# A change to a kernel

A Trainium2 kernel in Tile. Each change is traced through the code before it is run; then its result is given, and at the end why.

## The inputs

From the reference program:

~~~python
D_MODEL = 1024
BATCH = 1
SEQ = 2048
DEPTH = 2
DEC_BATCH = 1
DEC_SEQ = 512
PAST_LEN = 128
GLA_HEADS = 4
GLA_DK = 128
GLA_DV = 128
GLA_KW = GLA_HEADS * GLA_DK
GLA_WIDTH = GLA_HEADS * GLA_DV
GLA_RANK = 16
GLA_TAU = 16.0
GLA_CHUNK = 64
SWA_HEADS = 8
SWA_KV_HEADS = 2
SWA_GROUP = SWA_HEADS // SWA_KV_HEADS
SWA_HD = 64
SWA_WIDTH = SWA_HEADS * SWA_HD
SWA_KVW = SWA_KV_HEADS * SWA_HD
WINDOW = 128
BLOCK = 128
REL_BUCKETS = 32
REL_MAX_DIST = 128
CONV_WIDTH = D_MODEL
CONV_K = 3
DN_ALPHA = (2 * DEPTH) ** 0.25
DN_BETA = (8 * DEPTH) ** -0.25
LN_EPS = 1e-5
NORM_EPS = 1e-6
N_EVEN = (DEPTH + 1) // 2
N_ODD = DEPTH // 2
EVEN_SPLITS = (GLA_KW, GLA_KW, GLA_WIDTH, GLA_WIDTH, 2 * GLA_RANK, SWA_WIDTH, SWA_KVW, SWA_KVW, SWA_WIDTH)
EVEN_IN = sum(EVEN_SPLITS)
EVEN_MIX = GLA_WIDTH + SWA_WIDTH
ODD_IN = 4 * CONV_WIDTH
kernel_name = "hybrid_gla_swa_shortconv_encoder"
_drawn_inputs = setup_inputs
def setup_inputs(seed: int = 0) -> dict:
    key = jax.random.key(seed)
    ks = jax.random.split(key, 20)
    nrm = lambda k, shape, s: jax.random.normal(k, shape, jnp.float32) * s
    return {
        "x_prompt": nrm(ks[0], (BATCH, SEQ, D_MODEL), 1.0),
        "x_sample": nrm(ks[1], (DEC_BATCH, DEC_SEQ, D_MODEL), 1.0),
        "w_in_even": nrm(ks[2], (N_EVEN, D_MODEL, EVEN_IN), D_MODEL ** -0.5),
        "gla_w_up_fwd": nrm(ks[3], (N_EVEN, GLA_RANK, GLA_KW), GLA_RANK ** -0.5),
        "gla_b_fwd": nrm(ks[4], (N_EVEN, GLA_KW), 0.01),
        "gla_w_up_bwd": nrm(ks[5], (N_EVEN, GLA_RANK, GLA_KW), GLA_RANK ** -0.5),
        "gla_b_bwd": nrm(ks[6], (N_EVEN, GLA_KW), 0.01),
        "gla_norm_g": 1.0 + nrm(ks[7], (N_EVEN, GLA_DV), 0.01),
        "swa_sink": nrm(ks[8], (N_EVEN, SWA_HEADS), 0.5),
        "rel_bias": nrm(ks[9], (REL_BUCKETS, SWA_HEADS), 0.5),
        "w_out_even": nrm(ks[10], (N_EVEN, EVEN_MIX, D_MODEL), EVEN_MIX ** -0.5 * DN_BETA),
        "w_in_odd": nrm(ks[11], (N_ODD, D_MODEL, ODD_IN), D_MODEL ** -0.5),
        "conv_w": nrm(ks[12], (N_ODD, CONV_K, CONV_WIDTH), CONV_K ** -0.5),
        "w_out_odd": nrm(ks[13], (N_ODD, CONV_WIDTH, D_MODEL), CONV_WIDTH ** -0.5 * DN_BETA),
        "ln_g": 1.0 + nrm(ks[14], (DEPTH, D_MODEL), 0.01),
        "ln_b": nrm(ks[15], (DEPTH, D_MODEL), 0.01),
    }
def setup_inputs(seed=0):
    import zlib
    import numpy as np
    out = dict(_drawn_inputs(seed))
    spreads = {}
    factors = {'gla_w_up_fwd': 4.976,
     'gla_b_fwd': 26.457,
     'gla_w_up_bwd': 4.897,
     'gla_b_bwd': 24.829,
     'gla_norm_g': 27.114,
     'swa_sink': 64.0,
     'rel_bias': 7.166,
     'ln_g': 3.842,
     'ln_b': 3.696}
    for name, (base, spread) in spreads.items():
        noise = np.random.default_rng([zlib.crc32(name.encode()), seed]).standard_normal(out[name].shape)
        drawn = base * np.exp(spread * noise) if base else spread * noise
        out[name] = jnp.asarray(drawn.astype(out[name].dtype))
    for name, factor in factors.items():
        out[name] = (out[name] * factor).astype(out[name].dtype)
    return out
~~~

## The kernel

This version passes the check below. Parts that the changes do not touch are left out, as marked.

~~~python
import math
import numpy as np
import concourse.bass as bass
import concourse.bacc as bacc
import concourse.tile as tile
from concourse import mybir
from concourse.bass_utils import run_bass_kernel_spmd
F32 = mybir.dt.float32
F32R = mybir.dt.float32r
I32 = mybir.dt.int32
AF = mybir.ActivationFunctionType
ALU = mybir.AluOpType
# ... lines 13 to 31 left out
    qa, ka, va, za, gd, qb, kb, vb, zb = np.split(w, np.cumsum([512, 512, 512, 512, 32, 512, 128, 128]), axis=1)
    zbp = zb.reshape(D, 2, 4, 64).transpose(0, 2, 1, 3).reshape(D, 512)
    ch = np.concatenate([ka, qa, kb, qb, za, zbp], 1)
# ... lines 35 to 50 left out
    od = np.stack([m.reshape(8, 128, 8, 128).transpose(2, 1, 0, 3) for m in (z, cg, h, bg)], 1)
# ... lines 52 to 85 left out
class Model:
# ... lines 87 to 89 left out
        self.written, self.used, self.free, self.rings = {}, {}, {}, {}
        self.last = 0.0
        self.by, self.dram, self.held = {}, set(), set()
        self.pool, self.fresh, self.late = [], set(), []
# ... lines 94 to 98 left out
    def spare(self, tag, bufs):
        ring = self.rings.get(tag, [])
        return bufs - len([n for n in ring if n in self.held])
    def place(self, homes):
        best = None
        for home in homes:
            if self.spare(*home[1:]) > 0:
                n = self.next_free(*home[1:])
                at = 0.0 if n is None else self.idle(n)
                if best is None or at < best[0]:
                    best = (at, home)
        return best
# ... lines 111 to 113 left out
        at = max(self.written.get(name, (0.0, ""))[0], self.used.get(name, 0.0))
        for when, _, names in self.late:
# ... lines 116 to 142 left out
    def behind(self, at, op, outs, ins):
# ... lines 144 to 146 left out
        for a, b in reversed(self.pool):
            if a <= at < b:
                return b
# ... lines 150 to 166 stand in the diff
            self.bus = max(self.bus, at + 0.45) + size / 280e3
            end = max(at + 3.6, self.bus + 1.8)
        else:
            cost, more = self.cost(engine, op, outs, ins)
            if engine == "vector":
# ... lines 172 to 174 left out
            c[engine] = at + cost
            end = at + cost + more
            if engine != "tensor":
                self.last = max(self.last, end)
# ... lines 179 to 189 stand in the diff
        self.model, self.name, self.engine = model, name, engine
    def __getattr__(self, op):
        f = getattr(self.engine, op)
# ... lines 193 to 213 left out
        self.model = model
        self.n = 0
        self.done = {}
        self.side = []
        self.late = model.late
# ... lines 219 to 221 left out
    def mark(self, key, dt=0.0):
        self.done[key] = self.t + dt
    def add(self, gen, ready=0.0, first=False, rank=2):
        self.side.append([self.t + ready, self.n, gen, None, 0 if first else rank])
        self.n += 1
    def defer(self, fn, *tiles):
        self.late.append((self.model.when(tiles), fn, {t.tensor.name for t in tiles}))
# ... lines 229 to 231 left out
        now, keep = [], []
        for one in self.late:
            (now if everything or name in one[2] or (name is None and one[0] <= self.t) else keep).append(one)
        self.late = self.model.late = keep
        for one in now:
            one[1]()
    def force(self, *tiles):
        for t in tiles:
            while any(t.tensor.name in one[2] for one in self.late):
                self.flush(name=t.tensor.name)
# ... lines 242 to 249 left out
        self.model.last = 0.0
# ... lines 251 to 276 left out
        while key not in self.done:
# ... lines 278 to 303 left out
class Trunk:
    def __init__(self, tc, nc, I, y_out, ctx):
        self.model = Model()
        self.nc = Engines(nc, self.model)
        self.tc, self.I, self.y_out = tc, I, y_out
        self.flow = Flow(self.model)
        P = lambda name, bufs, **k: ctx.enter_context(tc.tile_pool(name=name, bufs=bufs, **k))
# ... lines 311 to 313 left out
        self.yp = P("yp", 4)
# ... lines 315 to 320 left out
        self.q_s = dr("q_s", (NC, 128, 512))
        self.k_s = dr("k_s", (NC, 128, 512))
        self.d_s = dr("d_s", (NC, 128, 2, 512))
# ... lines 324 to 326 left out
        self.qb_s = dr("qb_s", (NC, 128, 8, 128))
        self.kb_s = dr("kb_s", (2, 128, 2, T))
# ... lines 329 to 337 left out
        self.od_s = dr("od_s", (NG, 128, 8, 512))
        self.up = None
# ... lines 340 to 346 stand in the diff
        self.jobs, self.raws, self.cooking, self.cooked, self.coming = [], [], [], [], []
        self.large = [(self.yp, "y", 4)]
        self.half = [(self.md, "pr", 3)]
        self.mids = [(self.md, "md", 8)]
        self.spots = []
        self.model.dram = {x.tensor.name for x in list(vars(self).values()) + list(I.values()) if isinstance(x, bass.AP)}
    def new(self, pool, shape, dt, tag, bufs, hold=False):
        old = self.model.next_free(tag, bufs)
        while old is not None and any(old in one[2] for one in self.flow.late):
            self.flow.flush(name=old)
        t = pool.tile(list(shape), dt, tag=tag, name=tag, bufs=bufs)
        self.model.alloc(tag, old, t)
        if hold:
            self.model.held.add(t.tensor.name)
        return t
    def drop(self, *tiles):
        self.model.held -= {t.tensor.name for t in tiles}
# ... lines 364 to 375 left out
    def m2(self, shape=(128, 512), dt=F32, hold=False):
        return self.take(self.mids, shape, dt, hold)
    def e(self, shape, tag, dt=F32, bufs=1):
        return self.new(self.e2, shape, dt, tag, bufs)
    def sm(self, shape, tag, dt=F32):
        return self.new(self.small, shape, dt, tag, 2)
# ... lines 382 to 384 left out
    def take(self, homes, shape, dt=F32, hold=True):
        pool, tag, bufs = self.model.place(homes)[1]
        return self.new(pool, shape, dt, tag, bufs, hold)
# ... lines 388 to 397 left out
        todo = [1]
# ... lines 399 to 406 left out
    def cook(self):
        if not self.raws:
            if self.coming:
                self.coming[0]()
            else:
                self.fetch()
        if self.raws:
            raw, n = self.raws.pop(0)
            hi = self.new(self.wp, (128, 1024), F32R, "wh", 3, True)[:, :n]
            self.nc.scalar.copy(hi, raw)
            self.cooking.append((raw, hi, n))
# ... lines 418 to 427 left out
    def weight(self):
        self.cook_low()
        return self.cooked.pop(0)
    def split(self, raw, hi, lo):
# ... lines 432 to 459 stand in the diff
                for k, c in ks:
                    nc.tensor.matmul(p, xh(k), wh[:, c], start=(k == 0), stop=False)
                    nc.tensor.matmul(p, xl(k), wh[:, c], start=False, stop=False)
                    yield
            def low(xh, p):
                for k, c in ks:
                    nc.tensor.matmul(p, xh(k), wl[:, c], start=False, stop=(k == 7))
# ... lines 467 to 492 left out
        nc.scalar.activation(out, out, AF.Exp, scale=-1.0)
        nc.scalar.activation(out, out, AF.Ln, bias=1.0)
        def rest():
            nc.vector.scalar_tensor_tensor(out, z, 0.0, out, op0=ALU.min, op1=ALU.subtract)
            self.flow.defer(then, tile, z)
# ... lines 498 to 500 left out
        def rest():
            nc.scalar.activation(out, out, AF.Exp)
            self.flow.defer(product, tile, z)
# ... lines 504 to 513 left out
        nc.scalar.activation(out, var, AF.Ln, scale=scale, bias=eps)
        nc.scalar.activation(out, out, AF.Exp, scale=-0.5)
# ... lines 516 to 523 left out
        self.ident = load("ident", (128, 128))
# ... lines 525 to 530 left out
        self.one = c.tile([128, 1], F32, name="one")
        nc.vector.memset(self.one[:], 1.0)
    def make_up(self):
        nc, I = self.nc, self.I
        self.up = up = self.new(self.yp, (128, 2, 512), F32R, "y", 4, True)
        raw = self.e((128, 2, 512), "KK")
        low = self.e((128, 2, 512), "QQ")
        hi = self.e((128, 2, 512), "tA", F32R)
# ... lines 539 to 552 left out
    def load_up(self):
        self.up = self.new(self.yp, (128, 2, 512), F32R, "y", 4, True)
        self.nc.sync.dma_start(self.up[:].bitcast(F32), self.up_s)
    def setup_late(self):
        nc, c, I = self.nc, self.const, self.I
# ... lines 558 to 572 left out
        nc, I, c = self.nc, self.I, self.const
# ... lines 574 to 600 left out
    def st(self, hold=False):
        return self.new(self.stp, (128, 4, 512), F32R, "st", 8, hold)
    def release(self, key):
        self.drop(*self.owned.pop(key, ()))
    def cells(self, n, dt=F32R, three=False):
        out = []
        m = 3 if three else 1
        homes = [h for h in self.spots if (h[1] == "P") == three]
# ... lines 609 to 617 left out
    def let_go(self, cells):
        for t, i in cells:
            n = t.tensor.name
# ... lines 621 to 627 stand in the diff
        hi, lo = [], []
        self.x[key] = ((lambda k: hi[k]), (lambda k: lo[k]))
        own = self.owned[key] = []
        raws = []
        eager, homes = homes is not None, homes or self.half
        todo = list(range(8))
        def get():
            while todo and self.model.place(homes) and (not raws or eager or (
                    len(raws) < 6 and self.free_at(homes) <= self.flow.t and (
                    len(raws) < deep or self.model.bus <= self.flow.t + 1.0))):
# ... lines 638 to 656 stand in the diff
            r = raws.pop(0)
            if fix:
                nc.vector.tensor_copy(r[:, 511:512], self.fix[:, k:k + 1])
# ... lines 660 to 668 stand in the diff
                if k == 7:
                    self.flow.force(tiles[0])
            else:
# ... lines 672 to 678 stand in the diff
        for gate in gates:
            yield gate
        hi, lo = [], []
        self.x[key] = ((lambda k: hi[k // 4][:, k % 4]), (lambda k: lo[k // 4][:, k % 4]))
        own = self.owned[key] = []
        jobs = [(hf, t) for hf in range(2) for t in range(4)]
        raws = []
        todo = list(jobs)
        def get():
            while todo and (not raws or (len(raws) < 6 and self.free_at(self.half) <= self.flow.t
                                         and self.model.bus <= self.flow.t + 1.0)):
                hf, t = todo.pop(0)
                r = (4 * g + t) * 128
                y = self.take(self.half, (128, 512))
                nc.sync.dma_start(y[:], self.x1_s[r:r + 128, hf * 512:hf * 512 + 512])
                raws.append(y)
        for hf, t in jobs:
# ... lines 696 to 701 stand in the diff
            y = raws.pop(0)
            yield from self.bank()
            pt = self.pw((128, 4, 128), hold=True)
            for k in range(4):
                nc.tensor.transpose(pt[:, k], y[:, k * 128:k * 128 + 128], self.ident[:])
# ... lines 707 to 715 left out
    def prep_pair(self, p, gates, late):
        nc, flow = self.nc, self.flow
        for gate in gates:
            yield gate
        a, b = 2 * p, 2 * p + 1
        hi, lo = {}, {}
        X = self.pairs[p] = (hi, lo)
        hi[1], lo[1], hi[7] = (self.big_cells() for _ in range(3))
        cs = self.cells(12, three=True)
        lo[7], hi[6], lo[6] = cs[:4], cs[4:8], cs[8:]
        raw = {5: self.big_cells(F32), **{n: self.cells(4, F32) for n in (2, 4, 3)}}
        at = lambda c: c[0][:, c[1]]
        f32 = lambda c: at(c).bitcast(F32)
        todo, raws = [k + 4 * i for k in range(4) for i in range(2)], []
        def get():
            while todo and (len(raws) < 2 or (len(raws) < 4 and self.free_at(self.mids) <= flow.t
                                              and self.model.bus <= flow.t + 1.0)):
                k = todo.pop(0)
                x = self.take(self.mids, (128, 4, 128))
                nc.sync.dma_start(x[:], self.x1_s[512 * a:512 * a + 512, k * 128:k * 128 + 128]
                                  .rearrange("(t p) c -> p t c", p=128))
                raws.append(x)
        get()
        yield "normed_%d" % b
        ys = self.kept[b]
# ... lines 741 to 789 left out
        for n in (5, 2, 4, 3):
            hi[n] = self.big_cells() if n != 3 else self.cells(4)
            lo[n] = self.big_cells() if n in (5, 2) else self.cells(4) if n == 4 else []
            for k in range(4):
# ... lines 794 to 797 left out
                def low(h=h, l=l, r=r):
                    sub(nc.vector, l, at(r), h.bitcast(F32))
                    self.let_go([r])
                flow.defer(low, hi[n][k][0])
                yield []
# ... lines 803 to 832 stand in the diff
            flow.defer(lambda: (nc.sync.dma_start(self.v_s[4 * g + t, :, :336], v[:, :336]), left("gla_in")), v)
        def put_r(t, p):
            r = self.m2()
            nc.vector.tensor_copy(r[:, :176], p[:, :176])
            nc.vector.tensor_copy(gd[:, t], p[:, 304:336])
# ... lines 838 to 840 left out
            def rest():
                nc.vector.tensor_tensor(mk(r, 320, [[64, 2], [1, 64]]), pv, hi, op=ALU.subtract)
                flow.defer(store, r)
            def store():
                nc.sync.dma_start(self.v_s[4 * g + t, :, 336:], r[:, :176])
# ... lines 846 to 934 stand in the diff
        T1 = self.e((128, 2, 512), "tA")
        nc.sync.dma_start(q[:], self.q_s[c])
        nc.sync.dma_start(T1[:], self.d_s[c])
# ... lines 938 to 973 left out
                def copy():
                    km = kms[2 * s] = self.e((128, 512), "km", bufs=2)
                    kd = km[:].rearrange("p (b two s) -> p b two s", two=2, s=2 * s)
                    nc.scalar.copy(kd, mk(K, 0, [[4 * s, 128 // s], [512 + 2 * s, 2], [1, 2 * s]]))
# ... lines 978 to 1036 left out
        end = tots[128]
        A = self.e((128, 4, 128), "A")
# ... lines 1039 to 1097 left out
    def along_load(self, c, first, last):
        nc = self.nc
        X = self.e((128, 2, 512), ("tA", "QQ")[c % 2])
# ... lines 1101 to 1103 left out
        if c % 2:
            M = None if last else self.e((128, 512), "v")[:]
# ... lines 1106 to 1115 left out
        X, M, ga = ld
# ... lines 1117 to 1153 left out
        def store():
            nc.sync.dma_start(self.mix_s[c // 4, 0, :, :, t:t + 128], heads(ga))
            if c % 4 == 3:
                self.flow.mark("gla%d" % (c // 4), 4.0)
# ... lines 1158 to 1208 left out
    def span(self, c):
        c0, c1 = self.seq(c // 4)
        return (1 if c == c0 else 0), (2 if c == c1 - 1 else 3)
    def swa_front(self):
        nc = self.nc
# ... lines 1214 to 1220 stand in the diff
                return None
            key = (lambda c: c) if "done_e1_0" in done else (lambda c: (-(c // 4), c))
            return min(can, key=key)
        c = None
        while left:
# ... lines 1226 to 1278 left out
    def swa_back(self):
# ... lines 1280 to 1288 left out
        for n in range(40):
            while not self.blocks:
                yield 1.0
# ... lines 1292 to 1297 stand in the diff
                yield 0.3
            yield from self.bank()
            po = self.pw(hold=True)
# ... lines 1301 to 1337 left out
            def store(c=c, t=t, gb=gb):
                nc.sync.dma_start(self.mix_s[c // 4, 1, :, :, t:t + 128], gb[:])
                self.flow.mark("swa_%d" % c, 4.0)
            self.flow.defer(store, gb)
            V = gb = o = None
        self.drop(*self.bias)
        self.large.append((self.e2, "Q", 1))
# ... lines 1345 to 1351 stand in the diff
        for hf in range(2):
            nc.vector.bn_stats(st[:, hf], y[:, hf * 512:hf * 512 + 512])
        mv = self.sm((128, 2), "mv")
        nc.vector.bn_aggr(mv[:], st[:].rearrange("p a b -> p (a b)"))
        self.rstd(mv[:, 1:2], mv[:, 1:2], 1.0, self.eps[:, 0:1])
        yield
        nc.vector.scalar_tensor_tensor(y[:], y[:], mv[:, 0:1], g[:], op0=ALU.subtract, op1=ALU.mult)
        nc.vector.scalar_tensor_tensor(y[:], y[:], mv[:, 1:2], b[:], op0=ALU.mult, op1=ALU.add)
        def store():
# ... lines 1361 to 1366 stand in the diff
        yield
# ... lines 1368 to 1378 stand in the diff
            for gate in gates:
                yield gate
            homes = self.large
            for i, r in enumerate(rows):
                if key == "x1_0" and "swa_all" in self.flow.done:
                    homes = [(self.e2, "P", 4)]
                stage = "start_o%s%s" % ("e" if key[0] == "x" else "o", key[-1])
# ... lines 1386 to 1393 left out
    def end_weights(self):
        nc = self.nc
        yield "start_oo2"
        cs = self.cells(12, three=True) + self.cells(4)
        self.last_w = wh, wl = [[t[:, i] for t, i in x] for x in (cs[:8], cs[8:])]
        for kc in range(4):
# ... lines 1400 to 1415 left out
    def out_ln(self, W, stage, rows, dst, key, end=False):
# ... lines 1417 to 1420 left out
        tiles = [((lambda k, t=t: mh(k)[:, t * 128:t * 128 + 128]), (lambda k, t=t: ml(k)[:, t * 128:t * 128 + 128]))
                 for t in range(4)]
        ys = self.ys[key]
        def half(hf, i, p):
            y = ys[i]
            c = slice(hf * 512, hf * 512 + 512)
            nc.vector.scalar_tensor_tensor(y[:, c], y[:, c], ALPHA, p, op0=ALU.mult, op1=ALU.add)
        def first(i, p):
# ... lines 1429 to 1437 stand in the diff
            self.flow.add(self.norms(ys, rows, dst, key), 0.0, True)
            return
        yield "end_weights"
        wh, wl = self.last_w
        for i, ((xh, xl), r) in enumerate(zip(tiles, rows)):
# ... lines 1443 to 1452 left out
    def out_even(self, g):
        yield from self.out_ln(self.I["w_oe"], "oe%d" % g, range(4 * g, 4 * g + 4), self.x1_s, "x1_%d" % g)
    def out_odd(self, g):
        yield from self.out_ln(self.I["w_oo"], "oo%d" % g, range(4 * g, 4 * g + 4), self.y_out, "y_%d" % g, g == 3)
    def odd_one(self, cts):
        nc, flow = self.nc, self.flow
        yield "odd4"
        fh, fl = self.x["odd4"]
        for ct in cts:
# ... lines 1462 to 1474 left out
            def mix(tt=tt, cv=cv, cw=cw):
                nc.scalar.activation(cv[:], tt[:], AF.Copy, scale=cw(1))
                flow.defer(taps, cv)
# ... lines 1478 to 1484 left out
            flow.force(sz, cv)
            nc.vector.tensor_tensor(sz[:], pb[:], sz[:], op=ALU.mult)
            nc.vector.tensor_tensor(sz[:], sz[:], cv[:], op=ALU.mult)
            self.drop(cv)
# ... lines 1489 to 1496 stand in the diff
            self.release("odd4")
            flow.mark("end_odd4")
    def pair_order(self):
        return [(n, i) for n in range(16) for i in (1, 6, 7, 5, 2, 4, 3)]
    def pair_weights(self, p):
        nc, flow = self.nc, self.flow
        yield "units%d" % p
        ready, raws, sums = [(self.wp, "wh", 3), (self.wp, "wl", 2)], {}, {}
        homes = [(self.wp, "ws", 2)]
        def get(n):
            if n > 15:
                return True
            got = raws.setdefault(n, [])
            while len(got) < 2 and self.free_at(homes + self.large) <= flow.t:
                r = self.take(homes + self.large, (128, 1024))
                nc.sync.dma_start(r[:], self.I["w_od"][n // 2, ((1, 2), (0, 3))[n % 2][len(got)]]
                                  .rearrange("p k c -> p (k c)"))
                got.append(r)
            return len(got) == 2
        def low(w, src, key, done):
            for o in (0, 256):
                nc.gpsimd.tensor_tensor(w[:, 1, o:o + 256], src[:, o:o + 256], w[:, 0, o:o + 256].bitcast(F32),
                                        op=ALU.subtract)
            self.wblocks[key] = w
            flow.mark("wb_%d_%d_%d" % key)
            self.drop(*done)
# ... lines 1523 to 1561 left out
        for _ in range(2):
# ... lines 1563 to 1565 left out
        for _ in range(2):
# ... lines 1567 to 1574 left out
    def odd_pair(self, p):
        nc, flow = self.nc, self.flow
        hi, lo = self.pairs[p]
        gate = {1: "pair%d" % p, 2: "pair%d_2" % p, 5: "pair%d_5" % p, 4: "pair%d_4" % p, 3: "pair%d_3" % p}
        at = lambda c: c[0][:, c[1]]
# ... lines 1580 to 1585 left out
        add = lambda o, x, y: nc.vector.tensor_tensor(o, x, y, op=ALU.add)
# ... lines 1587 to 1674 left out
                    def store():
                        nc.sync.dma_start(self.od_s[2 * p:2 * p + 2, :, ct].rearrange("g p t -> p g t"),
                                          s[:].rearrange("p (g t) -> p g t", g=2))
                        self.drop(s)
                        if ct == 7:
                            flow.mark("od%d" % (2 * p), 4.0)
                            flow.mark("od%d" % (2 * p + 1), 4.0)
# ... lines 1682 to 1684 left out
        after = {1: after1, 6: after6, 7: after7, 5: after5, 2: after2, 4: after4, 3: after3}
        for n, i in self.pair_order():
# ... lines 1687 to 1710 left out
            if n == 15:
                self.let_go(hi[i] + lo[i])
                if i == 6:
                    flow.mark("free_pair%d" % p)
            yield
    def run(self):
# ... lines 1717 to 1728 stand in the diff
                self.jobs += self.jobs_out(I["w_oo"])[:4 if g == 3 else 8]
            elif what == "one":
                self.jobs += [j for ct in g for j in self.jobs_odd()[4 * ct:4 * ct + 4]]
            else:
                self.jobs.append("units%d" % g)
        mixed = lambda g: ["gla%d" % g] + ["swa_%d" % c for c in range(4 * g, 4 * g + 4)]
        od = lambda g: (lambda k: self.od_s[g, :, k])
# ... lines 1736 to 1740 left out
        first = self.prep("e1_4", begin, [], self.half + self.mids + [(self.e2, "pth", 2)])
        next(first)
        self.setup()
        for n, _ in enumerate(first):
            if n in (0, 6):
                self.cook()
                self.cook_low()
# ... lines 1748 to 1766 stand in the diff
        flow.add(self.prep("oo3", od(3), ["start_oo2"], deep=3), 0.0, True)
# ... lines 1768 to 1778 stand in the diff
                plan.append(("y_%d" % g, [gate], list(range(4 * g, 4 * g + 4)), self.x1_s))
        flow.add(self.residuals(plan), 0.0, True)
        flow.add(self.gla_stream(), rank=1)
        flow.add(self.swa_front())
# ... lines 1783 to 1789 stand in the diff
    from contextlib import ExitStack
    I = {n: nc.dram_tensor("in_" + n, a.shape, mybir.dt.from_np(a.dtype), kind="ExternalInput").ap()
# ... lines 1792 to 1807 left out
~~~

## The check

Each version is built for the chip and then run in the instruction-level simulator with its race detector on. The run must end, and the outputs must be finite and agree with the reference within bounds. A version can fail by a data race, a semaphore race, a deadlock, NaN or inf, wrong values, a read of memory that it has not written, or a refusal by the build. The simulator fills memory that was never written with NaN and refuses most reads of bytes that still belong to an earlier tile. Tile gives a tile its slot at its first write; tiles of one tag take their slots in the order in which the code first writes them, while other ready work may be reordered; a deadlock over slots is found when the kernel is built.

## Change 1, to the kernel above

~~~diff
--- before.py
+++ after.py
@@ -150,17 +150,25 @@
             if b <= at:
                 break
         return at
+    def parts(self, x):
+        n = x.tensor.name
+        if not n.startswith("st_"):
+            return (n,)
+        a = x.offset % 2048
+        b = a + sum(s * (m - 1) for s, m in list(x.ap)[1:])
+        return tuple((n, i) for i in range(a // 512, b // 512 + 1))
     def note(self, engine, op, outs, ins):
         c = self.clock
         at = c[engine]
         for x in outs + ins:
-            n = x.tensor.name
-            w, by = self.written.get(n, (0.0, ""))
-            if by != engine:
-                at = max(at, w)
-            at = max(at, self.free.get(n, 0.0))
+            for n in self.parts(x):
+                w, by = self.written.get(n, (0.0, ""))
+                if by != engine:
+                    at = max(at, w)
+            at = max(at, self.free.get(x.tensor.name, 0.0))
         for x in outs:
-            at = max(at, self.used.get(x.tensor.name, 0.0) if self.by.get(x.tensor.name) != engine else 0.0)
+            for n in self.parts(x):
+                at = max(at, self.used.get(n, 0.0) if self.by.get(n) != engine else 0.0)
         if engine == "sync":
             c[engine] = at + 0.45
             size = max(x.partition_size() * x.free_size() for x in outs) * 4
@@ -179,11 +187,13 @@
         for x in outs:
             self.fresh.discard(x.tensor.name)
             if x.tensor.name not in self.dram:
-                self.written[x.tensor.name] = (end, engine)
+                for n in {x.tensor.name, *self.parts(x)}:
+                    self.written[n] = (end, engine)
         for x in ins:
             if x.tensor.name not in self.dram:
-                self.used[x.tensor.name] = max(end, self.used.get(x.tensor.name, 0.0))
-                self.by[x.tensor.name] = engine
+                for n in {x.tensor.name, *self.parts(x)}:
+                    self.used[n] = max(end, self.used.get(n, 0.0))
+                    self.by[n] = engine
         return end
 class Noted:
     def __init__(self, model, name, engine):
@@ -340,7 +350,7 @@
         self.bst = None
         self.blocks = []
         self.x, self.owned, self.refs, self.pairs, self.wblocks = {}, {}, {}, {}, {}
-        self.kept = {}
+        self.kept, self.gd, self.G, self.left = {}, {}, {}, {}
         self.sf = None
         self.normed = None
         self.ys = {"%s_%d" % (k, g): [] for k in ("x1", "y") for g in range(NG)}
@@ -432,28 +442,33 @@
         nc = self.nc
         nc.scalar.copy(hi, raw)
         nc.vector.tensor_tensor(lo, raw, hi.bitcast(F32), op=ALU.subtract)
-    def dense_ch(self, xh, xl):
+    def dense_ch(self, xh, xl, w=None, last=True):
         nc = self.nc
-        wh, wl = self.weight()
+        wh, wl = w or self.weight()
         p = self.pd()
         for k in range(8):
             c = slice(k * 128, k * 128 + 128)
             nc.tensor.matmul(p[:], wh[:, c], xh(k), start=(k == 0), stop=False)
             nc.tensor.matmul(p[:], wh[:, c], xl(k), start=False, stop=False)
             yield
-        self.drop(wh)
-        self.cook()
+        if last:
+            self.drop(wh)
+            self.cook()
         for k in range(8):
             c = slice(k * 128, k * 128 + 128)
             nc.tensor.matmul(p[:], wl[:, c], xh(k), start=False, stop=(k == 7))
             if k % 2 and k < 7:
                 yield
-        self.drop(wl)
+        if last:
+            self.drop(wl)
         return p
-    def dense_tok(self, n, tiles, put):
+    def dense_tok(self, n, tiles, put, key):
         nc = self.nc
         out = []
         for kc in range(4):
+            for k in (2 * kc, 2 * kc + 1):
+                if "%s_k%d" % (key, k) not in self.flow.done:
+                    yield "%s_k%d" % (key, k)
             wh, wl = self.weight()
             ks = [(2 * kc + kk, slice(kk * n, kk * n + n)) for kk in range(2)]
             def high(xh, xl, p):
@@ -621,7 +636,7 @@
             self.refs[n] -= 1
             if not self.refs[n]:
                 self.drop(t)
-    def prep(self, key, src, gates, homes=None, hold=False, then=None, fix=None, deep=1):
+    def prep(self, key, src, gates, homes=None, then=None, fix=None, deep=1, each=None):
         nc = self.nc
         for g in gates:
             yield g
@@ -638,19 +653,24 @@
                 r = self.take(homes, (128, 512))
                 nc.sync.dma_start(r[:], src(todo.pop(0)))
                 raws.append(r)
-        get()
+        if not each:
+            get()
         yield then
         for k in range(8):
+            if each:
+                yield "%s_%d" % (each, k)
             get()
             while not raws:
                 yield 0.3
                 get()
             yield raws[:1]
             if k % 4 == 0:
-                tiles = [self.st(hold) for _ in range(2)]
+                while self.model.spare("st", 8) < 2:
+                    yield 0.3
+                tiles = [self.st(True) for _ in range(2)]
                 for x, t in zip((hi, lo), tiles):
                     x += [t[:, i] for i in range(4)]
-                own += tiles if hold else []
+                own += tiles
             if fix:
                 yield "fix_%d" % k
                 yield raws[:1]
@@ -660,9 +680,12 @@
                 yield [r]
             h, l = hi[k], lo[k]
             nc.scalar.copy(h, r[:])
-            def low(h=h, l=l, r=r):
+            def low(h=h, l=l, r=r, k=k):
                 nc.vector.tensor_tensor(l, r[:], h.bitcast(F32), op=ALU.subtract)
                 self.drop(r)
+                self.flow.mark("%s_k%d" % (key, k))
+                if k == 1:
+                    self.flow.mark(key)
             if deep > 1:
                 self.flow.defer(low, r, tiles[0])
                 yield []
@@ -672,7 +695,6 @@
                 yield
                 low()
             get()
-        self.flow.mark(key)
     def prep_odd(self, g, gates):
         nc = self.nc
         key = "odd%d" % g
@@ -696,6 +718,8 @@
             get()
             yield raws[:1]
             if t == 0:
+                while self.model.spare("st", 8) < 2:
+                    yield 0.3
                 for x in hi, lo:
                     x.append(self.st(True))
                     own.append(x[-1])
@@ -803,30 +827,31 @@
                 if k == 3 or n == 3:
                     flow.force(hi[n][k][0])
             flow.mark("pair%d_%d" % (p, n))
-    def jobs_e1(self):
-        I = self.I
-        return ([(I["w_tok"][i, kc].rearrange("p k c -> p (k c)"), 672) for i in range(2) for kc in range(4)]
-                + [(I["w_ch"][u].rearrange("p k c -> p (k c)"), 1024) for u in range(21)])
+    def jobs_tok(self):
+        return [(self.I["w_tok"][i, kc].rearrange("p k c -> p (k c)"), 672) for i in range(2) for kc in range(4)]
+    def jobs_ch(self, us):
+        return [(self.I["w_ch"][u].rearrange("p k c -> p (k c)"), 1024) for u in us]
     def jobs_out(self, W):
         return [(W[hf, kc].rearrange("p k c -> p (k c)"), 1024) for hf in range(2) for kc in range(4)]
     def jobs_odd(self):
         return [(self.I["w_od"][ct, j].rearrange("p k c -> p (k c)"), 1024) for ct in range(8) for j in range(4)]
-    def e1(self, g):
+    def e1_tok(self, g):
         nc, flow = self.nc, self.flow
         key = "e1_%d" % g
         yield key
         flow.mark("start_" + key)
         fh, fl = self.x[key]
-        cs = slice(4 * g, 4 * g + 4)
         tiles = [((lambda k, t=t: fh(k)[:, t * 128:t * 128 + 128]), (lambda k, t=t: fl(k)[:, t * 128:t * 128 + 128]))
                  for t in range(4)]
-        gd = self.sm((128, 4, 32), "gd")
-        stores = {"gla_in": 24, "done_e1_": 37}
+        gd = self.gd[g] = self.sm((128, 4, 32), "gd")
+        stores = {"gla_in": 24, "swa_in": 29, "done_sw": 33, "done_e1_": 37}
         def left(what):
-            for key in ("gla_in", "done_e1_") if what == "gla_in" else (what,):
+            keys = list(stores)
+            for key in keys[keys.index(what):]:
                 stores[key] -= 1
                 if not stores[key]:
                     flow.mark("%s%d" % (key, g), max(0.0, self.model.clock["sync"] - flow.t) + 4.5)
+        self.left[g] = left
         def put_v(t, p):
             v = self.m2()
             nc.scalar.copy(v[:, :336], p)
@@ -846,89 +871,98 @@
                 nc.sync.dma_start(self.vb_s[4 * g + t], r[:, 256:])
                 left("gla_in")
             flow.defer(rest, r, p)
-        yield from self.dense_tok(336, tiles, put_v)
-        early = not self.normed or self.normed in flow.done
-        if early and g < 4:
-            self.load_up()
-        yield from self.dense_tok(336, tiles, put_r)
-        if not early:
-            yield self.normed
-            self.load_up()
-        elif g == 4:
-            yield "up"
+        yield from self.dense_tok(336, tiles, put_v, key)
+        yield from self.dense_tok(336, tiles, put_r, key)
+    def e1_ch(self, groups, us):
+        nc, flow = self.nc, self.flow
+        G = self.G
+        if us[0] == 0:
+            if groups == (4,):
+                yield "up"
+            else:
+                if self.normed:
+                    yield self.normed + "_row1"
+                self.load_up()
         up = self.up
-        G = None
-        def decay(d, h):
-            flow.force(G)
+        def decay(g, d, h):
+            flow.force(G[g])
             p = self.pd()
-            nc.tensor.matmul(p[:], up[:, d, h * 128:h * 128 + 128], G[:], start=True, stop=True)
+            nc.tensor.matmul(p[:], up[:, d, h * 128:h * 128 + 128], G[g][:], start=True, stop=True)
             o = self.m2()
             def rest():
                 nc.scalar.activation(o[:], o[:], AF.Exp, scale=1.0 / 16.0)
                 flow.defer(lambda: (nc.sync.dma_start(
-                    self.d_s[cs, :, d, h * 128:h * 128 + 128].rearrange("c p t -> p c t"),
-                    o[:].rearrange("p (c t) -> p c t", c=4)), left("gla_in")), o)
+                    self.d_s[4 * g:4 * g + 4, :, d, h * 128:h * 128 + 128].rearrange("c p t -> p c t"),
+                    o[:].rearrange("p (c t) -> p c t", c=4)), self.left[g]("gla_in")), o)
             self.log_sig(p[:], o[:], o, rest)
-        def put(dst, h, o):
-            flow.defer(lambda: (nc.sync.dma_start(dst[cs, :, h * 128:h * 128 + 128].rearrange("c p t -> p c t"),
-                                                  o[:].rearrange("p (c t) -> p c t", c=4)), left("gla_in")), o)
-        for u in range(21):
-            if u == 14:
-                flow.mark("late_" + key)
-            p = yield from self.dense_ch(fh, fl)
+        def put(g, dst, h, o, what="gla_in"):
+            nc.sync.dma_start(dst[4 * g:4 * g + 4, :, h * 128:h * 128 + 128].rearrange("c p t -> p c t"),
+                              o[:].rearrange("p (c t) -> p c t", c=4))
+            self.left[g](what)
+        def split(g, u, p):
+            sc = 1.0 if u == 8 else 0.125
+            hi, lo = self.m2(dt=F32R), self.m2(dt=F32R)
+            nc.scalar.activation(hi[:], p[:], AF.Copy, scale=sc)
+            def rest():
+                nc.vector.scalar_tensor_tensor(lo[:], p[:], sc, hi[:].bitcast(F32), op0=ALU.mult, op1=ALU.subtract)
+                flow.defer(store, hi, lo)
+            def store():
+                for i, o in enumerate((hi, lo)):
+                    for hh in range(2):
+                        s = o[64 * hh:64 * hh + 64].bitcast(F32)
+                        if u == 8:
+                            for x in range(2):
+                                nc.sync.dma_start(self.kb_s[i, 64 * x:64 * x + 64, hh, g * 512:g * 512 + 512], s)
+                        else:
+                            nc.sync.dma_start(
+                                self.qb_s[4 * g:4 * g + 4, 64 * i:64 * i + 64, 2 * (u - 9) + hh].rearrange("c p t -> p c t"),
+                                s.rearrange("p (c t) -> p c t", c=4))
+                self.left[g]("swa_in")
+            flow.defer(rest, hi, lo, p)
+        def take(g, u, p):
             if u < 8:
                 o = self.m2()
                 if u < 4:
                     nc.scalar.copy(o[:], p[:])
-                    put(self.k_s, u, o)
+                    flow.defer(lambda: put(g, self.k_s, u, o), o)
                 else:
                     nc.scalar.activation(o[:], p[:], AF.Copy, scale=128.0 ** -0.5)
-                    put(self.q_s, u - 4, o)
+                    flow.defer(lambda: put(g, self.q_s, u - 4, o), o)
                 if u == 0:
                     pg = self.pd()
                     for t in range(4):
-                        nc.tensor.transpose(pg[:32, t * 128:t * 128 + 128], gd[:, t], self.ident[:])
-                    G = self.new(self.yp, (128, 512), F32R, "y", 4, True)
-                    nc.scalar.copy(G[0:32], pg[:32])
-                    nc.scalar.copy(G[64:96], pg[:32])
-                    nc.scalar.copy(G[96:128], self.one[96:128].broadcast_to([32, 512]))
-                    flow.defer(lambda: nc.vector.tensor_tensor(G[32:64], pg[:32], G[0:32].bitcast(F32),
-                                                               op=ALU.subtract), G, pg)
-                elif u > 1:
-                    decay((u - 2) // 4, (u - 2) % 4)
+                        nc.tensor.transpose(pg[:32, t * 128:t * 128 + 128], self.gd[g][:, t], self.ident[:])
+                    X = G[g] = self.new(self.yp, (128, 512), F32R, "y", 4, True)
+                    nc.scalar.copy(X[0:32], pg[:32])
+                    nc.scalar.copy(X[64:96], pg[:32])
+                    nc.scalar.copy(X[96:128], self.one[96:128].broadcast_to([32, 512]))
+                    flow.defer(lambda: nc.vector.tensor_tensor(X[32:64], pg[:32], X[0:32].bitcast(F32),
+                                                               op=ALU.subtract), X, pg)
             elif u < 13:
-                if u < 10:
-                    decay(1, u - 6)
-                sc = 1.0 if u == 8 else 0.125
-                hi, lo = self.m2(dt=F32R), self.m2(dt=F32R)
-                nc.scalar.activation(hi[:], p[:], AF.Copy, scale=sc)
-                def rest(hi=hi, lo=lo, p=p, sc=sc, u=u):
-                    nc.vector.scalar_tensor_tensor(lo[:], p[:], sc, hi[:].bitcast(F32), op0=ALU.mult, op1=ALU.subtract)
-                    flow.defer(lambda: store(hi, lo, u), hi, lo)
-                def store(hi=hi, lo=lo, u=u):
-                    for i, o in enumerate((hi, lo)):
-                        for hh in range(2):
-                            s = o[64 * hh:64 * hh + 64].bitcast(F32)
-                            if u == 8:
-                                for x in range(2):
-                                    nc.sync.dma_start(self.kb_s[i, 64 * x:64 * x + 64, hh, g * 512:g * 512 + 512], s)
-                            else:
-                                nc.sync.dma_start(
-                                    self.qb_s[cs, 64 * i:64 * i + 64, 2 * (u - 9) + hh].rearrange("c p t -> p c t"),
-                                    s.rearrange("p (c t) -> p c t", c=4))
-                    left("done_e1_")
-                flow.defer(rest, hi, lo, p)
+                split(g, u, p)
             else:
                 o = self.m2()
                 dst, h = self.ga_s if u < 17 else self.gb_s, (u - 13) % 4
                 self.silu(p[:], o[:], o, self.norm_g[:, 0:1] if u < 17 else None,
-                          lambda o=o, dst=dst, h=h: (nc.sync.dma_start(
-                              dst[cs, :, h * 128:h * 128 + 128].rearrange("c p t -> p c t"),
-                              o[:].rearrange("p (c t) -> p c t", c=4)), left("done_e1_")))
-            yield
+                          lambda: put(g, dst, h, o, "done_e1_" if u < 17 else "done_sw"))
+            if 1 < u < 10:
+                decay(g, (u - 2) // 4, (u - 2) % 4)
+        for u in us:
+            w = self.weight()
+            for i, g in enumerate(groups):
+                if u == 20:
+                    flow.mark("late_e1_%d" % g)
+                p = yield from self.dense_ch(*self.x["e1_%d" % g], w, i == len(groups) - 1)
+                take(g, u, p)
+                yield
             if u == 9:
-                self.drop(up, G)
-                up = G = self.up = None
+                self.drop(up, *(G[g] for g in groups))
+                up = self.up = None
+                G.clear()
+        if u == 16:
+            for g in groups:
+                self.release("e1_%d" % g)
+                flow.mark("end_e1_%d" % g)
     def gla_load(self, c):
         nc = self.nc
         q = self.e((128, 512), "qn")
@@ -1214,7 +1248,7 @@
         done = self.flow.done
         yield "bias"
         left = set(range(20))
-        ready = lambda c: all("done_e1_%d" % (x // 4) in done for x in range(c - 1 + self.span(c)[0], c - 1 + self.span(c)[1]))
+        ready = lambda c: all("swa_in%d" % (x // 4) in done for x in range(c - 1 + self.span(c)[0], c - 1 + self.span(c)[1]))
         def best():
             can = [c for c in left if ready(c)]
             if not can:
@@ -1292,6 +1326,7 @@
             c, kv, Pt = self.blocks[0]
             nk = self.span(c)[1] - self.span(c)[0]
             if kv == 0:
+                yield "done_sw%d" % (c // 4)
                 V, gb, o = load(c)
             yield [V, Pt]
             while self.model.spare("ps", 4) < 2:
@@ -1345,7 +1380,7 @@
         self.spots += [(self.e2, n, 1) for n in ("K0", "K1", "V")]
         self.spots += [(self.e2, "P", 4), (self.e2, "pth", 2), (self.e2, "ptl", 2), (self.e2, "gb", 2)]
         self.flow.mark("swa_all")
-    def norm(self, y, r, dst, key=None, keep=False):
+    def norm(self, y, r, dst, key=None, keep=False, one=None):
         nc = self.nc
         g, b = self.ln
         st = self.sm((128, 2, 6), "bst")
@@ -1361,6 +1396,8 @@
             nc.sync.dma_start(dst[r * 128:r * 128 + 128], y[:])
             if not keep:
                 self.drop(y)
+            if one:
+                self.flow.mark(one)
             if key:
                 self.flow.mark(key, 5.0)
         self.flow.defer(store, y)
@@ -1368,11 +1405,11 @@
     def norms(self, ys, rows, dst, key):
         keep = key in ("x1_1", "x1_3")
         for i, (y, r) in enumerate(zip(ys, rows)):
-            yield from self.norm(y, r, dst, key if i == len(ys) - 1 else None, keep)
+            yield from self.norm(y, r, dst, key if i == len(ys) - 1 else None, keep, "%s_row%d" % (key, i))
         if keep:
             self.kept[int(key[-1])] = ys
             self.flow.mark("normed_" + key[-1])
-        if key in ("x1_1", "y_4", "x1_3"):
+        if key in ("x1_4", "y_4", "x1_3"):
             yield from self.ln_load(0 if key == "y_4" else 1)
     def residuals(self, plan):
         for key, gates, rows, src in plan:
@@ -1429,9 +1466,9 @@
             if len(ys) <= i:
                 self.flow.until("res_%s_%d" % (key, i))
             half(0, i, p)
-        yield from self.dense_tok(512, tiles, first)
+        yield from self.dense_tok(512, tiles, first, stage)
         if not end:
-            yield from self.dense_tok(512, tiles, lambda i, p: half(1, i, p))
+            yield from self.dense_tok(512, tiles, lambda i, p: half(1, i, p), stage)
             self.release(stage)
             self.flow.mark("end_" + stage)
             self.normed = key
@@ -1489,8 +1526,7 @@
             def store(sz=sz, ct=ct):
                 nc.sync.dma_start(self.od_s[4, :, ct], sz[:])
                 self.drop(sz)
-                if ct == 7:
-                    flow.mark("od4", 4.0)
+                flow.mark("od4_%d" % ct, 4.0)
             flow.defer(store, sz)
             yield
         if ct == 7:
@@ -1717,12 +1753,16 @@
         flow, I = self.flow, self.I
         xT = lambda g: (lambda k: I["xT"][g, k // 4, :, k % 4])
         mix = lambda g: (lambda k: self.mix_s[g, k // 4, :, k % 4])
-        stages = [("e1", 4), ("e1", 3), ("e1", 2), ("e1", 1), ("oe", 4), ("e1", 0), ("one", range(8)), ("oe", 0),
-                  ("oe", 1), ("oo", 4), ("pair", 0), ("oe", 2), ("oe", 3), ("oo", 0), ("pair", 1),
-                  ("oo", 1), ("oo", 2), ("oo", 3)]
+        A, B = [*range(13), 17, 18, 19], [20, 13, 14, 15, 16]
+        stages = [("tok", 4), ("ch", ((4,), A + B)), ("tok", 3), ("ch", ((3,), A + B)),
+                  ("tok", 2), ("ch", ((2,), A + B)), ("tok", 1), ("ch", ((1,), A + B)), ("oe", 4),
+                  ("tok", 0), ("ch", ((0,), A + B)), ("one", range(8)), ("oo", 4), ("oe", 0), ("oe", 1), ("oe", 2), ("pair", 0),
+                  ("oe", 3), ("oo", 0), ("pair", 1), ("oo", 1), ("oo", 2), ("oo", 3)]
         for what, g in stages:
-            if what == "e1":
-                self.jobs += self.jobs_e1()
+            if what == "tok":
+                self.jobs += self.jobs_tok()
+            elif what == "ch":
+                self.jobs += self.jobs_ch(g[1])
             elif what == "oe":
                 self.jobs += self.jobs_out(I["w_oe"])
             elif what == "oo":
@@ -1748,19 +1788,19 @@
         flow.add(self.make_up(), 4.0, True)
         flow.add(self.setup_bias(), 20.0)
         flow.add(self.prep("e1_3", xT(3), ["start_e1_4"]), 60.0, True)
-        flow.add(self.prep("e1_2", xT(2), ["start_e1_3"]), 150.0, True)
-        flow.add(self.prep("e1_1", xT(1), ["start_e1_2"]), 150.0, True)
-        flow.add(self.prep("oe4", mix(4), ["start_e1_1"] + mixed(4)), 0.0, True)
-        flow.add(self.prep("e1_0", xT(0), ["start_oe4"]), 0.0, True)
+        flow.add(self.prep("e1_2", xT(2), ["start_e1_3"], then="end_e1_4"), 150.0, True)
+        flow.add(self.prep("e1_1", xT(1), ["start_e1_2"], then="end_e1_3"), 150.0, True)
+        flow.add(self.prep("oe4", mix(4), ["start_e1_1"] + mixed(4), then="end_e1_2"), 0.0, True)
+        flow.add(self.prep("e1_0", xT(0), ["start_oe4"], then="end_e1_1", deep=3), 0.0, True)
         flow.add(self.prep_odd(4, ["start_e1_0", "x1_4"]), 0.0, True)
         attention = ["swa_all", "gla_all"]
-        flow.add(self.prep("oe0", mix(0), ["start_odd4_4"] + mixed(0), deep=3), 0.0, True)
+        flow.add(self.prep("oo4", od(4), ["start_odd4_6"], deep=3, each="od4"), 0.0, True)
+        flow.add(self.prep("oe0", mix(0), ["start_oo4"] + mixed(0), deep=3), 0.0, True)
         flow.add(self.prep("oe1", mix(1), ["start_oe0"] + mixed(1), deep=3), 0.0, True)
-        flow.add(self.prep("oo4", od(4), ["start_oe1"], hold=True, deep=3), 0.0, True)
-        flow.add(self.prep_pair(0, attention + ["end_oe1"], "end_oo4"), 0.0, True)
-        flow.add(self.prep("oe2", mix(2), ["late_pair0"], then="free_pair0", deep=6), 0.0, True)
-        flow.add(self.prep("oe3", mix(3), ["start_oe2"], deep=3), 0.0, True)
-        flow.add(self.prep("oo0", od(0), ["start_oe3"], hold=True, deep=3), 0.0, True)
+        flow.add(self.prep("oe2", mix(2), ["start_oe1"] + mixed(2), deep=3), 0.0, True)
+        flow.add(self.prep_pair(0, attention + ["end_oe1"], "end_oe2"), 0.0, True)
+        flow.add(self.prep("oe3", mix(3), ["late_pair0"], then="free_pair0", deep=6), 0.0, True)
+        flow.add(self.prep("oo0", od(0), ["start_oe3"], deep=3), 0.0, True)
         flow.add(self.prep_pair(1, ["end_oe3"], "end_oo0"), 0.0, True)
         flow.add(self.prep("oo1", od(1), ["late_pair1"], then="free_pair1", fix=True, deep=6), 0.0, True)
         flow.add(self.prep("oo2", od(2), ["start_oo1", "od2"], deep=3), 0.0, True)
@@ -1768,11 +1808,11 @@
         for p in range(2):
             flow.add(self.pair_weights(p), 0.0, True)
         flow.add(self.end_weights())
-        late = {"e1": "late_e1_%s", "oe": "start_oe%s", "oo": "start_oo%s", "pair": "free_pair%s", "one": "start_odd4_%s"}
+        late = {"ch": "late_e1_%s", "oe": "start_oe%s", "oo": "start_oo%s", "pair": "free_pair%s", "one": "start_odd4_%s"}
         plan = []
         for n, (what, g) in enumerate(stages):
             before, h = stages[n - 1]
-            gate = late[before] % (h[-1] if before == "one" else h)
+            gate = late.get(before, "%s") % (h[-1] if before == "one" else h[0][0] if before == "ch" else h)
             if what == "oe":
                 plan.append(("x1_%d" % g, [gate], list(range(4 * g, 4 * g + 4)), I["x"]))
             elif what == "oo":
@@ -1783,7 +1823,7 @@
         flow.add(self.swa_back())
         def dense():
             for what, g in stages:
-                yield from {"e1": self.e1, "oe": self.out_even, "oo": self.out_odd, "one": self.odd_one,
+                yield from {"tok": self.e1_tok, "ch": lambda g: self.e1_ch(*g), "oe": self.out_even, "oo": self.out_odd, "one": self.odd_one,
                             "pair": self.odd_pair}[what](g)
         flow.run(dense())
 def build(nc, arrays):
~~~

### Trace

1. The diff, in order.
- `parts`/`note`: the timing model tracks "st" tiles by quarter; no instruction changes.
- `__init__`: dicts `gd`, `G`, `left`.
- `dense_ch`: optional weights, drop only on `last`. `dense_tok`: waits on `<key>_k<k>`.
- `prep`: tiles always held, waits for two spare "st" slots of 8, marks per k, marks `key` at k == 1, new `each`. `prep_odd`: the same spare wait.
- `e1` becomes `e1_tok` and `e1_ch`; channel order 0..12, 17, 18, 19, 20, 13..16; counters `swa_in`, `done_sw`.
- `swa_front` and `swa_back`: new gates. `norm`/`norms`: mark `_row<i>`; `ln_load` after x1_4 rather than x1_1.
- `odd_one`: `od4_<ct>` per channel tile instead of one `od4` at ct 7.
- `run`: oo4 moves before oe0, oe2 before pair 0; prep gates change, with oo4 at `start_odd4_6`, `each="od4"`.

2. Are the counters right? Per group, `put_v` gives 4 and `put_r` 4; u 0..7 give 8, decays 8: 24 = `gla_in`. u 8..12 add 5: 29. u 17..20 add 4: 33. u 13..16 add 4: 37. `keys[keys.index(what):]` lowers each later counter too, and each class's calls match. All four reach zero exactly.

3. Do the decays still pair with their heads? `decay(g, (u - 2) // 4, (u - 2) % 4)` for u = 2..9 gives d = 0, h = 0..3 at u = 2..5 and d = 1, h = 0..3 at u = 6..9. The old u = 8, 9 gave `decay(1, u - 6)`, h = 2, 3: the same. `self.drop(up, ...)` at u == 9 follows the last one. G's rows 0:32, 64:96 and 96:128 are copied and 32:64 deferred; `flow.force(G[g])` precedes the matmul that reads them.

4. Do weights match units? `jobs_ch(g[1])` queues the same list that `for u in us` walks, and `stages` drives both. One group per call makes `last` true every time, so `drop(wh)` and `cook()` remain.

5. Can "y" run out at e1_0? `up` and `G` need two slots of four. `yield self.normed + "_row1"` is "x1_4_row1", marked after `self.drop(y)` of rows 0 and 1. The next residuals (oo4) wait for `start_odd4_7`, well after u == 9. Two slots suffice.

6. Does the layer norm use the right gains? The order is oe4, load 1, oo4, load 0, oe0..oe3, load 1, oo0. `("x1_4", "y_4", "x1_3")` with `0 if key == "y_4" else 1` gives exactly that.

7. Can the held "st" tiles lock? Each prep holds 4 of 8. e1_4 + e1_3 fill it; e1_2 waits for `end_e1_4`, marked after `self.release`; e1_1, oe4 and e1_0 likewise. When oo4's prep starts, e1_0 is released and odd4 holds 4, so 4 are spare. No cycle here.

8. Are attention inputs written before their loads? qb_s, kb_s and vb_s are counted in `swa_in`; gb_s is covered by `yield "done_sw%d" % (c // 4)` before `load(c)`. The gates of `gla_stream` are left out, but the names `gla_in` and `done_e1_` keep their meaning. These places hold.

9. Does every read of `od_s[4]` in oo4's prep follow its store? Writer: `nc.sync.dma_start(self.od_s[4, :, ct], sz[:])`, then `flow.mark("od4_%d" % ct, 4.0)`. Reader: `nc.sync.dma_start(r[:], src(todo.pop(0)))` with `src` = `od_s[4, :, k]`. The gate is `yield "%s_%d" % (each, k)` at the top of trip k, but the load sits in `get()`, which pops the next index of `todo`, not k.

10. The condition in `get` is `not raws or eager or (len(raws) < 6 and ... len(raws) < deep ...)`. It never looks at `each`. With deep=3, `homes` is `self.half`, starting with three "pr" slots. Trip 0: od4_0 is done, `get()` may issue k = 0, 1, 2. One is popped, the deferred `low` drops its slot when it runs, and a later `get()` issues 3, and so on. The prefetch runs ahead of the gate by up to two or more tiles.

11. Could the lead stay inside stored tiles? The gate `start_odd4_6` presumably sits at the beginning of ct 6 (its mark is left out; its name and the residual gate `start_odd4_%s` agree). Then tiles 0..5 are stored or about to be, and 6 and 7 are not. One ct takes four weight units from `jobs_odd`, each 24 matmuls of 512 columns. The Trainium skill gives about 216 ns for an isolated warm matmul of that size, so the unit work is of the order of 20 us. Each prep load is 256 KiB, near 1 us of modelled bus plus 3.6 us latency, three in flight. Trips 0..5 therefore finish well within ct 6.

12. Can trip 5 end without fetching tile 6? After trip 5 pops its raw, the trailing `get()` sees `raws` empty or short. If empty, `not raws` alone admits the load when `place(homes)` finds a slot. oe0's prep waits for `start_oo4` and prep_odd(4) has finished, so "pr" has room. The load of `od_s[4, :, 6]` is emitted before trip 6 reaches `yield "od4_6"`; tile 7 probably goes with it, as 2 < deep. The removed gate, one `od4` marked at ct 7, would have covered all eight, though the old prep relied on `start_oe1`.

13. Would Tile's ordering repair this? It tracks dependencies in the order the code emits accesses. A read emitted first becomes a write-after-read for the later store: the store waits, and the load takes the old bytes. No race results. Nothing shown writes `od_s[4]` earlier; the pairs write only groups 0..3, later. The bytes are never written, so NaN by the simulator's fill.

14. What follows? `nc.scalar.copy(h, r[:])` and the subtraction carry NaN into k = 6 of oo4, whose matmuls sum over all k; every row of group 4's y becomes NaN. The bytes lie in an allocated DRAM tensor, so the natural finding is NaN on the way, though a report of an unwritten read is close.

15. Weighing: counters, decays, weights, slots and norms hold. The fault is the prefetch of `get()` past the per-tile gate `each`. It depends on the builder's modelled clock, but the trailing `get()` makes it nearly unavoidable for tile 6. Forecast: NaN first, with a never-written read as the nearest alternative name.

Verdict before the run: it produces NaN or inf (chance of passing: 8 in 100).

### Result

The version produced NaN or inf.

~~~text
NonfiniteError: od_s has 65536 nan elements, 100%
~~~

## Trying a fix

Steps 10 and 12 found it: `get()` pops ahead of gate `each`. The 65536 elements are one 128 by 512 `od_s` slice, 100% NaN. Testing each popped index covers every caller. The prep of oo0, now one stage nearer pair 0, likewise lacks `od0`.

~~~diff
--- before.py
+++ after.py
@@ -648,5 +648,5 @@
         todo = list(range(8))
         def get():
-            while todo and self.model.place(homes) and (not raws or eager or (
+            while todo and (not each or "%s_%d" % (each, 8 - len(todo)) in self.flow.done) and self.model.place(homes) and (not raws or eager or (
                     len(raws) < 6 and self.free_at(homes) <= self.flow.t and (
                     len(raws) < deep or self.model.bus <= self.flow.t + 1.0))):
@@ -1801,5 +1801,5 @@
         flow.add(self.prep_pair(0, attention + ["end_oe1"], "end_oe2"), 0.0, True)
         flow.add(self.prep("oe3", mix(3), ["late_pair0"], then="free_pair0", deep=6), 0.0, True)
-        flow.add(self.prep("oo0", od(0), ["start_oe3"], deep=3), 0.0, True)
+        flow.add(self.prep("oo0", od(0), ["start_oe3", "od0"], deep=3), 0.0, True)
         flow.add(self.prep_pair(1, ["end_oe3"], "end_oo0"), 0.0, True)
         flow.add(self.prep("oo1", od(1), ["late_pair1"], then="free_pair1", fix=True, deep=6), 0.0, True)
~~~

The next index is `8 - len(todo)`, so each load follows the mark made by its own store. At trip k with `raws` empty that index is k, whose gate has passed, so the retry loop cannot starve. `od0` is marked by pair 0, before oo0 is needed. The remaining risk is a hidden fault in the new stage order, such as four kept `y` tiles of x1_1 beside the residuals of oe2. Chance of passing: 72 in 100.

The patched version passed the check.

The run shows that the two changed lines together cure the fault; the patched version was not run on a chip. The test of the index in `get()` gives up only prefetch ahead of a store. The added `od0` gate was never run alone, so it is not proven: no run shows oo0 loading too early, and it may be more order than needed. "covers every caller" holds for the calls of `get()`; only the prep of oo4 passes `each`.

## Why change 1 failed

Tile orders accesses as the code emits them, so a read emitted before its store makes the store wait and takes the old bytes. A gate on a DRAM tile therefore has to be passed before the load is emitted. Before the change the prep of oo4 waited for `start_oe1`, two stages after the stage that writes these tiles. On a chip the emitted order would be the same, so stale DRAM would enter oo4 (not run).

The trace in hindsight. Steps 9 and 10 decided it, and step 13 turned that order into unwritten bytes. The result settles step 14's doubt between NaN and an unwritten-read report: the NaN was reported at `od_s` itself, so the copies and matmuls described there were not needed. The message names neither the group nor the channel tile: a slice of group 0, read by the prep of oo0, would have the same size. That the slice belongs to group 4 rests on steps 9 to 13, and tile 6 is likely.

One detail of step 11 is loose: `end = max(at + 3.6, self.bus + 1.8)` takes the larger of two times, so the bus time is not added to the 3.6 us; the conclusion there is unchanged. Recounted: 24, 29, 33 and 37 in step 2; 4 x 24 = 96 matmuls at 216 ns, about 20.7 us, in step 11; 256 KiB per load.

Step 11 rests on the left-out mark of `start_odd4_6`, and step 12 on a guess that "pr" has room and that tile 6 is the one. Step 8 leaves the gates of `gla_stream` unseen. No step weighed the "y" slots that x1_1 keeps beside the residuals of oe2; the patched version ran to its end with them.

To carry over. When one coarse completion gate is split into per-tile gates in a loop with a prefetcher, check that the gate tests the index the prefetcher is about to load, not the index the loop is about to consume.
